# A change to a kernel

A Trainium2 kernel in raw Bass. Each change is traced through the code before it is run; then its result is given, and at the end why.

## The inputs

From the reference program:

~~~python
D_MODEL = 1024
BATCH = 1
SEQ = 256
DEPTH = 2
BRANCH_WIDTH = 512
N_BRANCHES = 3
SWA_Q_HEADS = 8
SWA_KV_HEADS = 2
SWA_GROUP = SWA_Q_HEADS // SWA_KV_HEADS
SWA_HEAD_DIM = BRANCH_WIDTH // SWA_Q_HEADS
WINDOW = 128
N_BUCKETS = 32
MAX_DISTANCE = 128
CONV_CHANNELS = BRANCH_WIDTH
CONV_WIDTH = 31
MLA_HEADS = 8
MLA_Q_RANK = 256
MLA_KV_RANK = 128
MLA_NOPE_DIM = 64
MLA_ROPE_DIM = 32
MLA_V_DIM = BRANCH_WIDTH // MLA_HEADS
ROPE_THETA = 10000.0
Q_BLOCK = 128
D_FF = 4 * D_MODEL
EPS = 1e-6
NEG_INF = -1e30
IN_SPLIT_SIZES = (
    SWA_Q_HEADS * SWA_HEAD_DIM,
    SWA_KV_HEADS * SWA_HEAD_DIM,
    SWA_KV_HEADS * SWA_HEAD_DIM,
    2 * CONV_CHANNELS,
    MLA_Q_RANK,
    MLA_KV_RANK,
    MLA_ROPE_DIM,
    N_BRANCHES * D_MODEL,
)
IN_COLS = sum(IN_SPLIT_SIZES)
IN_SPLIT_POINTS = tuple(sum(IN_SPLIT_SIZES[: i + 1]) for i in range(len(IN_SPLIT_SIZES) - 1))
DEPTH_2 = 1
GRID_W = 64
CTX_LEN = 256
H_RET = 4
RET_DK = 128
RET_DV = 128
RET_W = H_RET * RET_DV
def setup_inputs(seed=0):
    out = dict(first_inputs(seed))
    for name, value in second_inputs(seed + 1).items():
        if name != "x":
            out[name + "_2"] = value
    return out
def setup_inputs(seed=0):
    import zlib
    import numpy as np
    out = dict(_drawn_inputs(seed))
    spreads = {}
    factors = {'swa_sinks': 5.902,
     'g_q_norm': 4.025,
     'g_kv_norm': 3.303,
     'b_conv_ln': 3.579,
     'norm_mix_post_2': 4.203,
     'norm_ffn_post_2': 6.246,
     'gdn_a_log_2': 2.812,
     'ret_gn_w_2': 4.008,
     'gdn_norm_w_2': 4.677}
    for name, (base, spread) in spreads.items():
        noise = np.random.default_rng([zlib.crc32(name.encode()), seed]).standard_normal(out[name].shape)
        drawn = base * np.exp(spread * noise) if base else spread * noise
        out[name] = jnp.asarray(drawn.astype(out[name].dtype))
    for name, factor in factors.items():
        out[name] = (out[name] * factor).astype(out[name].dtype)
    return out
~~~

## The kernel

This version passes the check below. Parts that the changes do not touch are left out, as marked.

~~~python
from contextlib import ExitStack
import numpy as np
import concourse.bass as bass
import concourse.mybir as mybir
ALU = mybir.AluOpType
ACT = mybir.ActivationFunctionType
AX = mybir.AxisListType
F32 = mybir.dt.float32
I32 = mybir.dt.int32
F32R = mybir.dt.float32r
P = 128
D = 1024
T = 256
KT = D // P
LAYERS = 2
# ... lines 16 to 20 left out
FF_TILES = 32
SEG = ((0, 128), (128, 384))
CHUNK = 4096
SLOTS = 4
# ... lines 25 to 44 left out
PLACE_PAIRS = tuple((n, n + 1) for n in range(0, MAIN_RING, 2))
# ... lines 46 to 63 left out
ORDER_OF_UNITS = unit_order()
# ... lines 65 to 68 left out
        for kind, r, _, _ in unit_parts(u):
# ... lines 70 to 80 left out
def piece_places():
    users = [[] for _ in range(MAIN_RING)]
    out = {}
    def last_use(a):
# ... lines 85 to 87 left out
        return 2 * ENTRIES[n][0] + 2 + (kind == "down")
    def other(a):
        return next((sum(pair) - a for pair in PLACE_PAIRS if a in pair), None)
    for n, kind in PIECES:
        if kind == "gate":
            pair = min(PLACE_PAIRS, key=lambda p: (max(last_use(a) for a in p), p))
        if kind == "down":
            place = min(range(MAIN_RING), key=lambda a: (last_use(a), -(last_use(other(a)) if other(a) is not None else 999), a))
        else:
            place = pair[kind == "up"]
# ... lines 98 to 100 left out
PLACE_OF = piece_places()
# ... lines 102 to 128 left out
def tables():
# ... lines 130 to 150 left out
    for n in range(7):
        b = 1 << n
        pair = (i[:, None] // (2 * b)) == (i[None, :] // (2 * b))
        low = pair & ((i[:, None] // b) % 2 == 1) & ((i[None, :] // b) % 2 == 0)
# ... lines 155 to 166 left out
PAIRS = (["q0", "q1", "kv", "cq", "ckv"] + ["u0", "u1", "c_norm", "u2", "u3"]
# ... lines 168 to 170 left out
         + [f"up{i}" for i in range(16)] + [f"down{i}" for i in range(4)])
# ... lines 172 to 174 left out
def at(l, per_layer, n):
    return l * per_layer + n
def build(nc, stream, experts, params_once, params_layer, consts, positions, ctx_t, x_t, small, wt_rows, out):
    with ExitStack() as ctx:
# ... lines 179 to 182 left out
        ps = ctx.enter_context(nc.psum_tensor("ps", [P, 8, 512], F32))
        mem_at = -(-nc.sbuf_base // 32) * 32
        mem = sb("mem", [P, SLOTS * CHUNK + ARENA])
        arena = mem[:, SLOTS * CHUNK:]
        def placed(name, at_, dims, dt=F32R):
            return nc.alloc_sbuf_tensor_at(name, [P, *dims], dt, offset=mem_at + 4 * at_)
# ... lines 189 to 192 left out
        lay_all = sb("lay_all", [P, LAYERS, LP_COLS])
# ... lines 194 to 218 left out
        relu = placed("relu", SLOTS * CHUNK + 22528, [2, 512], F32)
        rot = carve(24568, KT * T // 2)
        stat = carve(25600, 2, T)
        hx = carve(26112, KT, T)
        sq_in = carve(26112, KT, T)
        ARENA_AT = SLOTS * CHUNK
# ... lines 225 to 234 stand in the diff
        def x_gained(l):
            return carve(23552 if l else 6144, KT, T)
        bias_at = -(-nc.sbuf_base // 32) * 32
        bias = sb("bias", [P, HEADS, 384])
        rope_at = -(-nc.sbuf_base // 32) * 32
# ... lines 240 to 269 left out
        landed = [sem(f"chunk_or_expert_landed_{s}") for s in range(SLOTS)]
        used = [sem(f"chunk_used_{s}") for s in range(SLOTS)]
        full = [sem(f"bank_full_{b}") for b in range(2)]
        free = [sem(f"bank_free_{b}") for b in range(2)]
# ... lines 274 to 312 left out
        s_hd = sem("hidden_ready")
        s_hh = sem("hidden_rounded")
        s_wh = sem("weights_rounded_ready")
        s_wl = sem("weights_rest_ready")
        s_wu = sem("weights_half_used")
        s_end = sem("x_ready")
# ... lines 319 to 324 left out
                ins.then_inc(self.s, 1)
                self.eng.wait_ge(self.s, self.n)
            def restart(self):
                self.eng.sem_clear(self.s)
                self.n = 0
        def bank_of(name):
# ... lines 331 to 342 stand in the diff
        LAYER_AT = MOD_CHUNKS
        MIX_AT = MOD_CHUNKS + LAYERS * LAYER_CHUNKS
        MOD_FIRST = 4
        RK, RV, GK, GV, RQ, GQ, MIX_REST = (MIX_AT + c for c in range(7))
        ORDER = [LAYER_AT + c for c in range(LAYERS * LAYER_CHUNKS)]
# ... lines 348 to 350 left out
        S_BANK, T_BANK, Y_BANK = 2, 4, 6
# ... lines 352 to 367 left out
        def copy_bias_tile(act, i):
            act.wait_ge(s_bf, i + 1)
            nc.scalar.copy(bias_tile(i), ps[:, 2 + i, :]).then_inc(s_bc, 1)
# ... lines 371 to 445 left out
        main_at = [PIECE * n for n in range(6)] + [3 * CHUNK + PIECE, SLOTS * CHUNK] + [SLOTS * CHUNK + 4872 + PIECE * n for n in range(4)]
        main_place = [placed(f"expert_main_{n}", a, [PIECE], F32) for n, a in enumerate(main_at)]
        main_pair = {p[0]: placed(f"expert_main_{p[0]}_{p[1]}", main_at[p[0]], [CHUNK], F32) for p in PLACE_PAIRS}
        spare_in = [placed(f"spare_in_{n}", SLOTS * CHUNK + 13064 + CHUNK * n, [CHUNK], F32) for n in range(2)]
        spare_out = [placed(f"spare_out_{n}", SLOTS * CHUNK + a, [PIECE], F32) for n, a in enumerate((21256, 23304))]
        xg = [mem[:, 3 * CHUNK + 1024 * n:3 * CHUNK + 1024 * (n + 1)].rearrange("p (k s) -> p k s", k=KT) for n in range(2)]
        own_slot = placed("own_slot", SLOTS * CHUNK + 2824, [16, P])
        in_unit = placed("in_unit", 3 * CHUNK + 2048, [16, 3, UNITS])
# ... lines 454 to 458 left out
        y_hi = placed("y_rounded", SLOTS * CHUNK + 2824, [D])
        y_lo = placed("y_rest", SLOTS * CHUNK + 3848, [D])
# ... lines 461 to 526 left out
        for i, (q, s) in enumerate(STEPS):
# ... lines 528 to 533 left out
            for n in range(1, 4):
                F2 += [f"U{n}_{g}{d}" for d in range(2)]
# ... lines 536 to 539 left out
                F2 += [f"W0{n}_{g}{d}" for d in range(2)] + ([f"early{3 * i + 1}"] if n == 2 else []) + [f"W1{n}_{g}{d}" for d in range(2)]
                for d in range(2):
                    F2 += ([f"XU{n}_{g}{d}"] if n < 3 else []) + [f"UX{n}_{g}{d}"]
# ... lines 543 to 554 left out
        events = {name: sem(name) for name in (
# ... lines 556 to 559 left out
            "combined", "rows_copied", "rows_stored", "silu_done", "gathered_copied", "hidden_copied", "y_by_scalar",
# ... lines 561 to 570 left out
        main_landed = landed + [sem(f"expert_landed_{n}") for n in range(SLOTS, MAIN_RING)]
        counted = [16 * (NCHUNK // SLOTS) if n < SLOTS else 0 for n in range(MAIN_RING)]
# ... lines 573 to 576 left out
        def main_wait(pe, n, *kinds):
            for kind in kinds:
                place, _, earlier = PLACE_OF[n, kind]
                pe.wait_ge(main_landed[place], counted[place] + 16 * (earlier + 1))
        def in_wait(pe, n):
            if ENTRIES[n][1] == "main":
                main_wait(pe, n, "gate", "up")
# ... lines 584 to 586 left out
        def out_wait(pe, n):
            if ENTRIES[n][1] == "main":
                main_wait(pe, n, "down")
# ... lines 590 to 600 left out
        def main_free(eng, n, kind):
# ... lines 602 to 605 left out
            if used_by == "down":
# ... lines 607 to 629 left out
        def second_tensor(pe):
            pend = [SLOTS - 1]
            chunk_at = [LAYERS * LAYER_CHUNKS]
            ones_m = ones[:, :]
            def mul(o, lhs, rhs, start, stop, **kw):
                mm = nc.tensor.matmul(o, lhs, rhs, start=start, stop=stop, **kw)
                if pend and start and not stop:
                    mm.then_inc(used[pend.pop()], 1)
                return mm
            def take():
                c = chunk_at[0]
                chunk_at[0] += 1
                pe.wait_ge(landed[c % SLOTS], 16 * (c // SLOTS + 1))
                return slot_raw[c % SLOTS][:, :]
            def spent():
                assert not pend
                pend.append((chunk_at[0] - 1) % SLOTS)
            def done(mm, name):
                mm.then_inc(full2[b2(name)], 1)
            def stats(name, src, nk, n, o=0):
                room(pe, name)
                for k in range(nk):
                    mm = mul(bank2(name)[:, o:o + n], ones_m, src(k), k == 0, k == nk - 1)
                done(mm, name)
            def mod_chunk(i):
                w = take().rearrange("p (f k n) -> p k f n", f=4, k=KT)
                room(pe, f"m{i}")
                for k in range(KT):
                    j = k % 4
                    mm = mul(bank2(f"m{i}", 4)[32 * j:32 * j + 32], csil_w[:, k, :], w[:, k], k < 4, k >= 4)
                done(mm, f"m{i}")
                spent()
            def turn_mod(name, first):
                room(pe, name)
                for i in range(first, first + 4):
                    pe.wait_ge(E_("mod_rows"), i + 1)
                    for f in range(4):
                        o = 2 * (4 * (i - first) + f)
                        mm = nc.tensor.matmul(bank2(name)[:, o:o + 2], mod_row(i)[:, f * P:(f + 1) * P], lane[:, 0:2], start=True, stop=True)
                    mm.then_inc(E_("mod_turned"), 1)
                done(nc.tensor.matmul(bank2(name)[:, 64:66], mod_row(first + 3)[:, 0:P], lane[:, 0:2], start=True, stop=True), name)
# ... lines 671 to 676 stand in the diff
            pe.wait_ge(E_("pairs_summed"), 2)
            stats("fin", lambda k: sq_x[:, k, :], 2, T)
            for i in range(1, MOD_FIRST):
                mod_chunk(i)
            pe.wait_ge(E_("pairs_summed"), 3)
            stats("xnorm", lambda k: sq2[:, k, 0:T], 2, T)
            turn_mod("mt0", 0)
            def token_tiles(nm, w, tiles):
                for t in tiles:
# ... lines 686 to 688 left out
                    for k in range(KT):
                        if nm == "rk" and t == 0 and k % 2 == 0:
                            pe.wait_ge(E_("modulated"), k // 2 + 1)
                        mm = mul(bank2(f"{nm}{t}"), hT[:, k, t * P:(t + 1) * P], w[:, k * 512:(k + 1) * 512], k == 0, k == KT - 1)
                    done(mm, f"{nm}{t}")
            def conv_features(nm):
                w = take()
                for h in range(4):
                    room(pe, f"{nm}{h}")
                    for k in range(KT):
                        mm = mul(bank2(f"{nm}{h}"), w[:, (h * KT + k) * P:(h * KT + k + 1) * P], hT[:, k, :], k == 0, k == KT - 1)
                    done(mm, f"{nm}{h}")
                spent()
            def features(names, w, rhs, nk, o=0):
                for i, name in enumerate(names):
                    room(pe, name)
                    for j in range(2):
                        for k in range(nk):
                            a = o + ((2 * i + j) * nk + k) * P
                            mm = mul(bank2(name, 2)[:, j, :], w[:, a:a + P], rhs(k), k == 0, k == nk - 1)
                    done(mm, name)
            def unit_sums(names, src, first):
                for i, name in enumerate(names):
                    pe.wait_ge(E_("unit_squares"), first + i)
# ... lines 713 to 741 left out
            for t in range(4):
                for k in range(KT):
                    mm = mul(bank2("gab")[:, 16 * t:16 * t + 16], hT[:, k, t * P:(t + 1) * P], w_small[:, 16 * k:16 * k + 16], k == 0, k == KT - 1)
# ... lines 745 to 809 left out
            def early(n):
# ... lines 811 to 814 left out
                for k in range(KT):
                    a = ((n % 4) * KT + k) * P
                    mm = mul(bank2(name)[:, 0:T], early_chunk[0][:, a:a + P], xh(k), k == 0, k == KT - 1)
# ... lines 818 to 926 left out
            def squares_part(first):
                def part(k):
                    pe.wait_ge(E_("squares"), first + k // 2)
# ... lines 930 to 941 left out
        def experts_tensor(pe):
# ... lines 943 to 964 left out
            def shared_in(t, first, last):
                main_wait(pe, 0, "gate", "up")
# ... lines 967 to 996 left out
            main_wait(pe, 0, "down")
            pe.wait_ge(E_("hidden_copied"), 2)
# ... lines 999 to 1017 left out
            def rows_of(i, j):
                _, _, first, width = unit_parts(ORDER_OF_UNITS[i])[j]
                return slice(first, first + width)
            def gate_up(i):
                pe.wait_ge(E_("gathered_copied"), 2 * i + 2)
                pe.wait_ge(E_("hidden_copied"), 2 + i)
# ... lines 1024 to 1036 left out
            def down(i):
                pe.wait_ge(E_("hidden_copied"), i + 3)
# ... lines 1039 to 1086 left out
        def second_scalar(act):
            link = Step(act, E_("scalar_step_2"))
            A = nc.scalar.activation
            for i in range(4):
                act.wait_ge(s_end, 4 * (LAYERS - 1) + i + 1)
                A(sq_x[:, 2 * i:2 * i + 2, :], xT[:, 2 * i:2 * i + 2, :], ACT.Square).then_inc(E_("squares"), 1)
            act.wait_ge(s_end, 4 * LAYERS)
            act.dma_start(c2, consts[:, CP_FIRST:]).then_inc(E_("loads2"), 16)
            act.dma_start(w_small, small).then_inc(E_("loads2"), 16)
            def copy_mod(i):
# ... lines 1097 to 1099 left out
                nc.scalar.copy(mod_row(i), bank2(f"m{i}")).then_inc(E_("mod_rows"), 1)
# ... lines 1101 to 1105 left out
            for i in range(4):
                act.wait_ge(E_("x_steps"), i + 1)
                A(sq2[:, 2 * i:2 * i + 2, 0:T], xT[:, 2 * i:2 * i + 2, :], ACT.Square).then_inc(E_("squares"), 1)
# ... lines 1109 to 1138 left out
            def conv_input(name, dst, dims):
                got(act, name)
                nc.scalar.copy(dst, bank2(name, dims)).then_inc(E_("conv_inputs"), 1)
# ... lines 1142 to 1152 left out
            for h in range(4):
                act.wait_ge(E_("convs"), h + 1)
                link(A(gkT[:, h, :], gkT[:, h, :], ACT.Silu))
                A(gkt[:, h, :, :].rearrange("p h d -> p (h d)"), gkT[:, h, :], ACT.Square).then_inc(E_("unit_squares"), 1)
# ... lines 1157 to 1159 left out
            for i in range(2):
                act.wait_ge(E_("convs"), 2 * i + 6)
                link(A(gqT[:, 2 * i:2 * i + 2, :], gqT[:, 2 * i:2 * i + 2, :], ACT.Silu))
                A(gvt[:, i, :, :].rearrange("p (a h) d -> p a (h d)", a=2), gqT[:, 2 * i:2 * i + 2, :], ACT.Square).then_inc(E_("unit_squares"), 1)
# ... lines 1164 to 1323 left out
            for i in range(4):
                got(act, f"wo{i}")
                A(sq_post[:, 2 * i:2 * i + 2, :], bank2(f"wo{i}", 2), ACT.Square, scale=0.5).then_inc(E_("squares"), 1)
            act.wait_ge(E_("mean_squares"), 12)
            A(stat3[:, 0:T], stat3[:, 0:T], ACT.Sqrt).then_inc(E_("roots"), 1)
            for i in range(4):
                act.wait_ge(E_("x_steps"), i + 5)
                A(sq_post[:, 2 * i:2 * i + 2, :], xT[:, 2 * i:2 * i + 2, :], ACT.Square).then_inc(E_("squares"), 1)
# ... lines 1332 to 1339 left out
        def experts_scalar(act, link):
# ... lines 1341 to 1343 left out
            for i in range(4):
                act.wait_ge(E_("turned"), i + 1)
                nc.scalar.copy(rows_in[1 + i // 2][:, 512 * (i % 2):512 * (i % 2) + 512], ps[:, 4 + i, :]).then_inc(E_("rows_copied"), 1)
# ... lines 1347 to 1351 left out
            def copy_hidden(dst, bank, n):
                act.wait_ge(E_("hidden_turned"), n)
                nc.scalar.copy(dst, ps[:, bank, 0:256].rearrange("p (k s) -> p k s", k=2)).then_inc(E_("hidden_copied"), 1)
            for t in range(2):
                copy_hidden(hidT[:, t, :, :], t, t + 1)
            def copy_gathered(i, half):
                act.wait_ge(E_("gathered"), 2 * i + half + 1)
                nc.scalar.copy(xg[i % 2][:, 4 * half:4 * half + 4, :], ps[:, rows_bank(i, half), :].rearrange("p (k s) -> p k s", k=4)).then_inc(E_("gathered_copied"), 1)
            for half in range(2):
                copy_gathered(0, half)
            for i in range(UNITS):
# ... lines 1363 to 1370 left out
                for half in range(2):
# ... lines 1372 to 1374 left out
                    nc.scalar.copy(y_hi[:, 512 * half:512 * half + 512], ps[:, 2 + half, :]).then_inc(E_("y_by_scalar"), 1)
# ... lines 1376 to 1390 left out
        def sync_tail(sp):
            for s in range(SLOTS):
                sp.wait_ge(used[s], NCHUNK // SLOTS + 1)
# ... lines 1394 to 1451 left out
        def second_vector(dve):
            link = Step(dve, E_("vector_step_2"))
            tt, ts, stt = nc.vector.tensor_tensor, nc.vector.tensor_scalar, nc.vector.scalar_tensor_tensor
# ... lines 1455 to 1459 left out
            def sum_pairs(sq, first):
                for i in range(1, 4):
                    dve.wait_ge(E_("squares"), first + i)
# ... lines 1463 to 1882 left out
            def hidden(dst, src, bank, weight, n):
                dve.wait_ge(E_("silu_done"), n)
                if weight is None:
                    tt(dst, src, ps[:, bank, 256:512], ALU.mult).then_inc(E_("expert_hidden_ready"), 1)
                else:
                    stt(dst, src, weight, ps[:, bank, 256:512], ALU.mult, ALU.mult).then_inc(E_("expert_hidden_ready"), 1)
# ... lines 1889 to 1966 left out
            for i in range(UNITS):
# ... lines 1968 to 1972 left out
                for half in range(2):
                    dve.wait_ge(E_("y_by_scalar"), 2 * i + half + 1)
                    o = slice(512 * half, 512 * half + 512)
                    tt(y_lo[:, o], ps[:, 2 + half, :], y_hi[:, o].bitcast(F32), ALU.subtract).then_inc(E_("y_by_vector"), 1)
# ... lines 1977 to 1991 left out
        def _(sp):
# ... lines 1993 to 2000 left out
            for i, chunk in enumerate(ORDER):
                if i == 0:
                    continue
                sp.wait_ge(used[i % SLOTS], i // SLOTS + 1)
                sp.dma_start(slot_raw[i % SLOTS][:, :], stream[chunk]).then_inc(landed[i % SLOTS], 16)
# ... lines 2006 to 2010 left out
        def _(pool):
            spare_loads(pool)
        @block.tensor
        def _(pe):
# ... lines 2015 to 2018 left out
            def mul(o, lhs, rhs, start, stop):
                mm = nc.tensor.matmul(o, lhs, rhs, start=start, stop=stop)
                if pending and start and not stop:
                    mm.then_inc(used[pending.pop()], 1)
                return mm
# ... lines 2024 to 2027 left out
            for l in range(LAYERS):
# ... lines 2029 to 2033 left out
                def done(mm, name, chunk=None):
                    mm.then_inc(full[bank_of(name)], 1)
# ... lines 2036 to 2075 left out
                for i in range(4):
                    if i == 2:
                        pe.wait_ge(s_cq, at(l, 3, 2))
                        wait_free(pe, "c_norm", l)
                        for k in range(2):
                            nc.tensor.matmul(pair("c_norm")[:, 0, :], ones_m, csq[:, k, :], start=(k == 0), stop=(k == 1))
                        done(nc.tensor.matmul(pair("c_norm")[:, 1, :], ones_m, csq[:, 2, :], start=True, stop=True), "c_norm")
# ... lines 2083 to 2101 left out
                for t in range(2):
                    wait_free(pe, f"vup{t}", l)
                    done(nc.tensor.matmul(ps[:, bank_of(f"vup{t}"), :], ckvT[:, 0, t * P:(t + 1) * P],
                                          slot_raw[2][:, 3328:3840], start=True, stop=True), f"vup{t}")
                spent(2)
                def scores(n):
# ... lines 2108 to 2121 left out
                    for t, (a, e) in enumerate(SEG):
                        mm = nc.tensor.matmul(ps[:, S_BANK + n % 2, a:e], q[:, t * P:(t + 1) * P], k[:, 0:e - a], start=True, stop=True)
# ... lines 2124 to 2172 left out
                def conv_mean():
                    pe.wait_ge(s_cv, at(l, 1, 1))
                    wait_free(pe, "conv_mean", l)
                    for k in range(4):
                        mm = mul(pair("conv_mean")[:, 0, :], ones_m, conv[:, k, :], k == 0, k == 3)
                    done(mm, "conv_mean")
                def conv_var():
                    pe.wait_ge(s_cc, at(l, 1, 1))
                    wait_free(pe, "conv_var", l)
                    for k in range(4):
                        mm = mul(pair("conv_var")[:, 0, :], ones_m, upad[:, k, 0:T], k == 0, k == 3)
# ... lines 2184 to 2203 left out
                for i in range(4):
                    c = 14 + i // 2
                    if i % 2 == 0:
                        wait_chunk(pe, l, c)
                    wait_free(pe, f"out{i}", l)
                    for j in range(2):
                        mm = tiles(f"out{i}", c, (i % 2 * 2 + j) * 1024, P, lambda k: merged[:, k, :], KT, j)
# ... lines 2211 to 2227 stand in the diff
                        wait_chunk(pe, l, c)
                    wait_free(pe, f"up{i}", l)
                    for j in range(2):
                        for k in range(KT):
# ... lines 2232 to 2238 stand in the diff
                        spent(c)
                    if i == 3:
                        pe.wait_ge(s_ss, at(l, 2, 2))
                        for k in range(2):
                            mm = mul(ps[:, SUM_BANK, 0:T], ones_m, sq_mlp[:, k, :], k == 0, k == 1)
                        mm.then_inc(s_st, 1)
                for i in range(4):
                    wait_free(pe, f"down{i}", l)
                    for j in range(2):
                        c = 24 + 2 * i + j
# ... lines 2249 to 2257 stand in the diff
            second_tensor(pe)
        def gate_conv(act, l):
            act.wait_ge(s_cv, at(l, 1, 1))
            act.wait_ge(s_cl, at(l, 2, 1))
            nc.scalar.activation(upad[:, :, 0:T], conv[:, :, :], ACT.Square).then_inc(s_cc, 1)
# ... lines 2263 to 2270 left out
        def _(act):
            link = Step(act, a_chain)
            for l in range(LAYERS):
# ... lines 2274 to 2277 left out
                for i in range(4):
                    if l:
                        act.wait_ge(s_end, 4 * (l - 1) + i + 1)
# ... lines 2281 to 2285 left out
                for i in range(4):
                    nc.scalar.activation(sq_in[:, 2 * i:2 * i + 2, :], xT[:, 2 * i:2 * i + 2, :], ACT.Square).then_inc(s_sq, 1)
# ... lines 2288 to 2294 left out
                nc.scalar.copy(kv[:, :, :], pair("kv")).then_inc(free[bank_of("kv")], 1)
# ... lines 2296 to 2299 left out
                nc.scalar.activation(csq[:, 0:2, :], pair("cq"), ACT.Square).then_inc(s_cq, 1)
                nc.scalar.copy(cqT[:, :, :], pair("cq")).then_inc(free[bank_of("cq")], 1)
                wait_full(act, "ckv", l)
                nc.scalar.activation(csq[:, 2, :], pair("ckv")[:, 0, :], ACT.Square).then_inc(s_cq, 1)
                nc.scalar.copy(ckvT[:, 0, :], pair("ckv")[:, 0, :])
                link(nc.scalar.copy(ckvT[64:96, 1, :], pair("ckv")[64:96, 1, :]))
                act.sem_inc(free[bank_of("ckv")], 1)
# ... lines 2307 to 2310 left out
                for i in range(4):
# ... lines 2312 to 2317 left out
                    nc.scalar.activation(tanh_g[:, i % 2, :], pair(f"u{i}")[:, 1, :], ACT.Tanh, scale=0.5).then_inc(s_tg, 1)
# ... lines 2319 to 2323 left out
                for i in range(4):
                    wait_full(act, f"qup{i}", l)
                    link(nc.scalar.copy(qcat[0:96, 2 * i:2 * i + 2, :], pair(f"qup{i}")[0:96]))
                    act.sem_inc(free[bank_of(f"qup{i}")], 1)
                    act.sem_inc(s_up, 1)
                for i in range(2):
                    wait_full(act, f"kup{i}", l)
                    for j in range(2):
                        z = nc.scalar.copy(kcat[0:64, 4 * i + j:4 * i + j + 3:2, :], pair(f"kup{i}")[64 * j:64 * j + 64])
                    link(z)
                    act.sem_inc(free[bank_of(f"kup{i}")], 1)
                    act.sem_inc(s_up, 2)
                for t in range(2):
                    wait_full(act, f"vup{t}", l)
                    link(nc.scalar.copy(vm[:, t, :], ps[:, bank_of(f"vup{t}"), :]))
                    act.sem_inc(free[bank_of(f"vup{t}")], 1)
                    act.sem_inc(s_up, 1)
                gate_at = [0]
                def gate_tanh():
# ... lines 2343 to 2345 left out
                    if g == 11:
                        nc.scalar.activation(gates[:, 2 * g:2 * g + 2, :], pair(f"gate{g}"), ACT.Tanh, scale=0.5).then_inc(free[bank_of(f"gate{g}")], 1)
                    else:
                        nc.scalar.activation(gates[:, 2 * g:2 * g + 2, :], pair(f"gate{g}"), ACT.Tanh, scale=0.5).then_inc(free[bank_of(f"gate{g}")], 1)
# ... lines 2350 to 2357 left out
                def copy_turned(n):
# ... lines 2359 to 2361 left out
                    nc.scalar.copy(pT[:, n % 4, :], ps[:, T_BANK + n % 2, 0:384]).then_inc(s_pt, 1)
                def copy_y(m):
                    act.wait_ge(s_pv, at(l, 16, 2 * m + 2))
                    y = m if m < 4 else 4 + m
                    nc.scalar.copy(yT[:, y, :], ps[:, Y_BANK + m % 2, 0:T]).then_inc(s_y, 1)
# ... lines 2367 to 2379 left out
                def round_half(n):
                    c = 16 + n // 2
                    wait_chunk(act, l, c)
                    if n >= 3:
                        act.wait_ge(s_wu, at(l, 31, n - 2))
                    nc.scalar.copy(w_hi[:, n % 3, :], slot_raw[c % SLOTS][:, (n % 2) * 2048:(n % 2) * 2048 + 2048]).then_inc(s_wh, 1)
# ... lines 2386 to 2388 left out
                for i in range(4):
                    wait_read(act, f"out{i}", l)
                    for k in (2 * i, 2 * i + 1):
                        z = nc.scalar.activation(hm_hi[:, k, :], xT[:, k, :], ACT.Identity, scale=L_(l, "g_mlp", k))
                    z.then_inc(s_hh, 1)
# ... lines 2394 to 2408 stand in the diff
                        nc.scalar.activation(ctx_sq[:, :, :], ctxT, ACT.Square).then_inc(E_("squares"), 1)
                link.restart()
            second_scalar(act)
        @block.vector
        def _(dve):
            link = Step(dve, v_chain)
            tt, ts, stt = nc.vector.tensor_tensor, nc.vector.tensor_scalar, nc.vector.scalar_tensor_tensor
# ... lines 2416 to 2422 left out
            def bias_masks():
# ... lines 2424 to 2428 left out
                tt(delta[:, 8:256], vec[:, rel0 + 8:rel0 + 256], vec[:, rel0:rel0 + 248], ALU.subtract)
# ... lines 2430 to 2436 left out
                link(stt(thr_of[:, :], lane[:, 0:1], -1e30, thr_of[:, :], ALU.mult, ALU.add))
                tt(picked[:, :, :], delta[:, :].rearrange("p (b h) -> p h b", h=HEADS),
                   lane[:, :].rearrange("p (o b) -> p o b", o=1).broadcast_to([P, HEADS, N_BUCKETS]), ALU.mult)
                link(ts(own_q[:, :, :], own_q[:, :, :], thr_of[:, 0:1], None, ALU.subtract))
# ... lines 2441 to 2453 left out
            def angles():
# ... lines 2455 to 2461 left out
                for n in range(2):
# ... lines 2463 to 2467 left out
                    link(stt(R, K, -c1, A, ALU.mult, ALU.add))
                    link(stt(R, K, -c2, R, ALU.mult, ALU.add))
                    link(stt(R, K, -c3, R, ALU.mult, ALU.add))
# ... lines 2471 to 2476 left out
            for l in range(LAYERS):
                ts(half_w[:, :], lay_all[:, l, LP["w_dw"]:LP["w_dw"] + 4 * CONV_W], 0.5, None, ALU.mult)
                def over_tokens(n):
                    return stat[:, 0, :].rearrange("p (o t) -> p o t", o=1).broadcast_to([P, n, T])
# ... lines 2481 to 2483 left out
                def q_scaled(i):
                    wait_full(dve, f"q{i}", l)
                    tt(qT[:, 2 * i:2 * i + 2, :], pair(f"q{i}"), over_tokens(2), ALU.mult).then_inc(free[bank_of(f"q{i}")], 1)
# ... lines 2487 to 2494 left out
                for k in (0, 4):
                    z = tt(hx[:, k:k + 4, :], x_gained(l)[:, k:k + 4, :], over_tokens(4), ALU.mult)
# ... lines 2497 to 2504 left out
                def glu(i):
                    dve.wait_ge(s_tg, at(l, 4, i + 1))
                    stt(upad[:, i, CONV_W - 1:], tanh_g[:, i % 2, :], 1.0, pair(f"u{i}")[:, 0, :], ALU.add, ALU.mult).then_inc(free[bank_of(f"u{i}")], 1)
# ... lines 2508 to 2511 left out
                ts(stat[:, 0, :], pair("c_norm")[:, 0, :], 1.0 / 256, EPS, ALU.mult, ALU.add)
                link(ts(stat[:, 1, :], pair("c_norm")[:, 1, :], 1.0 / 128, EPS, ALU.mult, ALU.add))
                dve.sem_inc(free[bank_of("c_norm")], 1)
                nc.vector.reciprocal(stat[:, :, :], stat[:, :, :]).then_inc(s_var, 1)
                dve.wait_ge(s_std, at(l, 3, 2))
                for k in range(2):
                    stt(cqT[:, k, :], cqT[:, k, :], L_(l, "g_q", k), stat[:, 0, :], ALU.mult, ALU.mult)
                stt(ckvT[:, 0, :], ckvT[:, 0, :], L_(l, "g_kv", 0), stat[:, 1, :], ALU.mult, ALU.mult).then_inc(s_cn, 1)
# ... lines 2520 to 2544 left out
                def conv_steps(n):
                    for k, w in taps[tap_at[0]:tap_at[0] + n]:
# ... lines 2547 to 2550 left out
                        else:
                            z = stt(conv[:, k, :], u, tap, conv[:, k, :], ALU.mult, ALU.add)
# ... lines 2553 to 2555 left out
                def soften(n):
# ... lines 2557 to 2566 left out
                    link(stt(p_, ps[:, S_BANK + n % 2, 0:384], float(scale), m, ALU.mult, ALU.add))
# ... lines 2568 to 2592 left out
                def conv_centre():
                    wait_full(dve, "conv_mean", l)
                    link(ts(stat[:, 0, :], pair("conv_mean")[:, 0, :], 1.0 / 512, None, ALU.mult))
                    dve.sem_inc(free[bank_of("conv_mean")], 1)
                    for k in range(4):
                        z = tt(conv[:, k, :], conv[:, k, :], stat[:, 0, :], ALU.subtract)
                    z.then_inc(s_cl, 1)
                def conv_scale():
                    wait_full(dve, "conv_var", l)
                    link(ts(stat[:, 0, :], pair("conv_var")[:, 0, :], 1.0 / 512, EPS, ALU.mult, ALU.add))
                    dve.sem_inc(free[bank_of("conv_var")], 1)
# ... lines 2604 to 2608 left out
                for b in range(3):
                    n = (0, 2, 1)[b]
                    for i in range(4):
# ... lines 2612 to 2616 left out
                        if b == 0:
                            stt(merged[:, 2 * i:2 * i + 2, :], g, 1.0, pair(name), ALU.add, ALU.mult).then_inc(free[bank_of(name)], 1)
# ... lines 2619 to 2622 left out
                        else:
                            stt(g, g, 1.0, pair(name), ALU.add, ALU.mult).then_inc(free[bank_of(name)], 1)
# ... lines 2625 to 2627 left out
                def rest_half(n):
# ... lines 2629 to 2631 left out
                    tt(slot_lo[c % SLOTS][:, o], slot_raw[c % SLOTS][:, o], w_hi[:, n % 3, :].bitcast(F32), ALU.subtract).then_inc(s_wl, 1)
                for i in range(4):
                    wait_full(dve, f"out{i}", l)
                    xs = xT[:, 2 * i:2 * i + 2, :]
                    stt(xs, pair(f"out{i}"), 0.5, xs, ALU.mult, ALU.add).then_inc(free[bank_of(f"out{i}")], 1)
# ... lines 2637 to 2651 stand in the diff
                        for n in (4, 2):
                            link(tt(sq_mlp[:, 0:n, :], sq_mlp[:, 0:n, :], sq_mlp[:, n:2 * n, :], ALU.add))
                        dve.sem_inc(s_ss, 1)
# ... lines 2655 to 2660 stand in the diff
                    if l == LAYERS - 1 and n == 23:
                        dve.wait_ge(E_("squares"), 1)
                        link(tt(ctx_sums, ctx_sq[:, 0:4, :], ctx_sq[:, 4:8, :], ALU.add))
                        link(tt(ctx_sums[:, 0:2, :], ctx_sums[:, 0:2, :], ctx_sums[:, 2:4, :], ALU.add))
                        dve.sem_inc(E_("pairs_summed"), 1)
                    i = (n - 21) // 4
                    if n in (21, 25, 29, 33):
# ... lines 2668 to 2675 stand in the diff
            second_vector(dve)
def _tiles(w, cols):
    k = w.shape[0] // P
    return w[:, cols].reshape(k, P, -1).transpose(1, 0, 2).reshape(P, -1)
def _chunks(parts):
    out, cur, n = [], [], 0
    for a in parts:
# ... lines 2683 to 2691 left out
def _features(w, first, count, width=P):
    return [_tiles(w, np.arange(first + i * width, first + (i + 1) * width)) for i in range(count)]
def _layer_stream(w_in, w_q_up, w_kv_up, w_branch, w_out, w_up, w_down):
    r = np.arange
    parts = [_tiles(w_in, np.concatenate([r(64 * j, 64 * j + 64), r(64 * (j + 4), 64 * (j + 4) + 64)])) for j in range(4)]
    parts += _features(w_in, 512, 1) + _features(w_in, 640, 1) + _features(w_in, 1792, 2)
# ... lines 2698 to 2704 left out
    rest = _features(w_in, 2208, 24)
    for n in (0, 2, 1):
        rest += _features(w_branch[n], 0, 8)
    rest += _features(w_out, 0, 8) + _features(w_up, 0, 32) + _features(w_down, 0, 8)
    return np.concatenate([_chunks(parts), _chunks(c2), _chunks(u), _chunks(rest)])
def _mix_stream(w_in, w_ret, w_gdn, w_o):
    r = np.arange
    S = 2064
    parts = [_tiles(w_in, r(0, 512)), _tiles(w_in, r(512, 1024))]
    parts += _features(w_in, 1024, 8)
    rest = [_tiles(w_in, r(S, S + 512))]
    rest += _features(w_in, S + 1024, 4) + _features(w_in, S + 512, 4) + _features(w_in, S + 1536, 4)
    rest += _features(w_in, S + 2048, 16)
    rest += _features(w_ret, 0, 8) + _features(w_gdn, 0, 8) + _features(w_o, 0, 8)
    return np.concatenate([_chunks(parts), _chunks(rest)])
# ... lines 2720 to 2723 left out
def arrays_of(i):
    a = {k: np.asarray(v) for k, v in i.items()}
    stream = [_chunks(_features(a["w_mod_2"][0], 0, 48))]
    for l in range(LAYERS):
# ... lines 2728 to 2731 left out
    assert stream.shape[0] == MOD_CHUNKS + LAYERS * LAYER_CHUNKS + MIX_CHUNKS, stream.shape
    gate = np.concatenate([a["w_gate_2"][0], a["w_sh_gate_2"]])
    up = np.concatenate([a["w_up_2"][0], a["w_sh_up_2"]])
    down = np.concatenate([a["w_down_2"][0], a["w_sh_down_2"]])
    n = EXPERTS + 1
    gu = np.stack([gate, up], 1).reshape(n, 2, 8, P, 2, P).transpose(0, 3, 1, 4, 2, 5).reshape(n, P, CHUNK)
    dn = down.reshape(n, 2, P, 8, P).transpose(0, 2, 3, 1, 4).reshape(n, P, 2048)
    experts = np.concatenate([gu, dn], 2)
    lay = np.zeros((P, LAYERS, LP_COLS), np.float32)
    for l in range(LAYERS):
# ... lines 2742 to 2777 left out
~~~

## The check

Each version is built for the chip and then run in the instruction-level simulator with its race detector on. The run must end, and the outputs must be finite and agree with the reference within bounds. A version can fail by a data race, a semaphore race, a deadlock, NaN or inf, wrong values, a read of memory that it has not written, or a refusal by the build. The simulator fills memory that was never written with NaN and refuses most reads of bytes that still belong to an earlier tile.

## Change 1, to the kernel above

~~~diff
--- before.py
+++ after.py
@@ -225,10 +225,10 @@
         slot_raw = [placed(f"slot_{n}", CHUNK * n, [CHUNK], F32) for n in range(SLOTS)]
         slot_lo = [placed(f"slot_{n}_rest", CHUNK * n, [CHUNK]) for n in range(SLOTS)]
         w_hi = placed("weights_rounded", ARENA_AT + 16384, [3, CHUNK // 2])
-        hm_hi = placed("h_mlp_rounded", ARENA_AT + 26112, [KT, T])
-        hm_lo = placed("h_mlp_rest", ARENA_AT + 23552, [KT, T])
-        ff_hi = placed("ff_rounded", ARENA_AT, [FF_TILES, T])
-        ff_lo = placed("ff_rest", ARENA_AT + 8192, [FF_TILES, T])
+        hm = placed("h_mlp_rest_and_rounded", ARENA_AT + 23552, [2, 2560])[:, :, 0:KT * T].rearrange("p o (k t) -> p o k t", k=KT)
+        hm_lo, hm_hi = hm[:, 0], hm[:, 1]
+        ff = placed("ff_rest_and_rounded", ARENA_AT, [2, FF_TILES, T])
+        ff_lo, ff_hi = ff[:, 0], ff[:, 1]
         sq_mlp = carve(14336, KT, T)
         SUM_BANK = 6
         ctx_sq = carve(26112, KT, T)
@@ -331,12 +331,23 @@
             return PAIR_AT[name] % 2
         def pair(name):
             return ps[:, bank_of(name), :].rearrange("p (h t) -> p h t", h=2)
+        def parts(name):
+            b = S_BANK + 2 * bank_of(name)
+            v = ps[:, b:b + 2, :].rearrange("p j (o t) -> p j o t", o=2)
+            return v[:, :, 0, :], v[:, :, 1, :]
         def wait_free(eng, name, l):
             eng.wait_ge(free[bank_of(name)], at(l, BANK_PAIRS, PAIR_AT[name] // 2 + 1))
         def wait_read(eng, name, l):
             eng.wait_ge(free[bank_of(name)], at(l, BANK_PAIRS, PAIR_AT[name] // 2 + 2))
         def wait_full(eng, name, l):
             eng.wait_ge(full[bank_of(name)], at(l, BANK_PAIRS, PAIR_AT[name] // 2 + 1))
+        HIDDEN_COPIES = 4 + 2 * 16 + 3
+        def hidden_copied(l, i):
+            return at(l, HIDDEN_COPIES, 4 + (2 * i + 1 if i < 16 else 17 + i))
+        def hidden_rounded(l, i):
+            return at(l, HIDDEN_COPIES, 4 + 2 * i + 2)
+        def rest_ready(l, i):
+            return at(l, 32, min(2 * i + 3, 32))
         def wait_chunk(pe, l, c):
             pe.wait_ge(landed[c % SLOTS], at(l, 16 * LAYER_CHUNKS // SLOTS, 16 * (c // SLOTS + 1)))
         NCHUNK = MOD_CHUNKS + LAYERS * LAYER_CHUNKS + MIX_CHUNKS
@@ -671,6 +682,7 @@
             for name in ("down2", "down3"):
                 pe.sem_inc(full2[b2(name)], 1)
             pe.wait_ge(s_csil, 1)
+            wait_read(pe, "down2", LAYERS - 1)
             mod_chunk(0)
             pe.wait_ge(E_("pairs_summed"), 1)
             stats("cnorm", lambda k: ctx_sums[:, k, :], 2, T)
@@ -2211,17 +2223,22 @@
                     done(mm, f"out{i}")
                     if i % 2 == 1:
                         spent(c)
-                def three(o, n, k, lo, x_hi, x_lo, start, stop, first):
+                def three(name, j, n, k, lo, x, start, stop, first):
                     pe.wait_ge(s_wl, at(l, 32, n + 1))
                     hi = w_hi[:, n % 3, k * P:(k + 1) * P]
-                    if first:
-                        mul(o, hi, x_hi, start, False)
-                    else:
-                        nc.tensor.matmul(o, hi, x_hi, start=start, stop=False)
-                    mm = nc.tensor.matmul(o, hi, x_lo, start=False, stop=False)
+                    if name == "down3":
+                        o, (x_lo, x_hi) = pair(name)[:, j, :], (x[:, 0, :], x[:, 1, :])
+                        mul(o, hi, x_lo, start, False)
+                        mm = nc.tensor.matmul(o, hi, x_hi, start=False, stop=False)
+                        if first:
+                            mm.then_inc(s_wu, 1)
+                        return nc.tensor.matmul(o, lo, x_hi, start=False, stop=stop)
+                    bank = ps[:, S_BANK + 2 * bank_of(name) + j, :]
+                    mul(bank, hi, x, start, False)
+                    mm = nc.tensor.matmul(bank[:, T:2 * T], lo, x[:, 1, :], start=False, stop=stop)
                     if first and n:
                         mm.then_inc(s_wu, 1)
-                    return nc.tensor.matmul(o, lo, x_hi, start=False, stop=stop)
+                    return mm
                 for i in range(16):
                     c = 16 + i // 2
                     if i % 2 == 0:
@@ -2232,7 +2249,7 @@
                             if i == 0 and j == 0:
                                 pe.wait_ge(s_h, at(l, 5, 2 + k // 2))
                             o = (i % 2 * 2 + j) * 1024 + k * P
-                            mm = three(pair(f"up{i}")[:, j, :], i, j * KT + k, slot_lo[c % SLOTS][:, o:o + P], hm_hi[:, k, :], hm_lo[:, k, :],
+                            mm = three(f"up{i}", j, i, j * KT + k, slot_lo[c % SLOTS][:, o:o + P], hm[:, :, k, :],
                                        k == 0, k == KT - 1, j == 0 and k == 0)
                     done(mm, f"up{i}")
                     if i % 2 == 1:
@@ -2249,9 +2266,9 @@
                         wait_chunk(pe, l, c)
                         for k in range(FF_TILES):
                             if i == 0 and j == 0 and k % 2 == 0:
-                                pe.wait_ge(s_hd, at(l, 16, k // 2 + 1))
-                            mm = three(pair(f"down{i}")[:, j, :], 16 + 4 * i + 2 * j + k // 16, k % 16, slot_lo[c % SLOTS][:, k * P:(k + 1) * P],
-                                       ff_hi[:, k, :], ff_lo[:, k, :], k == 0, k == FF_TILES - 1, k % 16 == 0)
+                                pe.wait_ge(s_hd, rest_ready(l, k // 2))
+                            mm = three(f"down{i}", j, 16 + 4 * i + 2 * j + k // 16, k % 16, slot_lo[c % SLOTS][:, k * P:(k + 1) * P],
+                                       ff[:, :, k, :], k == 0, k == FF_TILES - 1, k % 16 == 0)
                         if j == 1:
                             done(mm, f"down{i}")
                         spent(c)
@@ -2394,15 +2411,25 @@
                 nc.scalar.activation(sq_mlp[:, :, :], xT[:, :, :], ACT.Square).then_inc(s_sq, 1)
                 if l == LAYERS - 1:
                     act.dma_start(ctxT, ctx_t).then_inc(E_("loads2"), 16)
+                def copy_rest(name, i):
+                    wait_full(act, name, l)
+                    rest, _ = parts(name)
+                    nc.scalar.copy(relu[:, i % 2, :].rearrange("p (h t) -> p h t", h=2), rest).then_inc(s_hh, 1)
                 for i in range(16):
-                    wait_full(act, f"up{i}", l)
                     if i >= 2:
-                        act.wait_ge(s_hd, at(l, 16, i - 1))
-                    nc.scalar.activation(relu[:, i % 2, :], ps[:, bank_of(f"up{i}"), :], ACT.Relu).then_inc(free[bank_of(f"up{i}")], 1)
-                    wait_read(act, f"up{i}", l)
-                    nc.scalar.activation(ff_hi[:, 2 * i:2 * i + 2, :], relu[:, i % 2, :].rearrange("p (h t) -> p h t", h=2), ACT.Square).then_inc(s_hh, 1)
+                        act.wait_ge(s_hd, rest_ready(l, i - 2))
+                    copy_rest(f"up{i}", i)
                     round_half(i + 3)
+                    act.wait_ge(s_hd, at(l, 32, 2 * i if i else 1))
+                    nc.scalar.copy(ff_hi[:, 2 * i:2 * i + 2, :], relu[:, i % 2, :].rearrange("p (h t) -> p h t", h=2)).then_inc(s_hh, 1)
                 for n in range(19, 32):
+                    if n in (22, 26, 30):
+                        i = (n - 22) // 4
+                        if i < 2:
+                            act.wait_ge(s_hd, rest_ready(l, 14 + i))
+                        else:
+                            act.wait_ge(s_end, at(l, 4, i - 1))
+                        copy_rest(f"down{i}", i)
                     round_half(n)
                     if l == LAYERS - 1 and n == 21:
                         act.wait_ge(E_("loads2"), 16)
@@ -2637,15 +2664,22 @@
                     if i < 3:
                         rest_half(i)
                     wait_read(dve, f"out{i}", l)
-                    dve.wait_ge(s_hh, at(l, 20, i + 1))
+                    dve.wait_ge(s_hh, at(l, HIDDEN_COPIES, i + 1))
                     for k in (2 * i, 2 * i + 1):
                         z = stt(hm_lo[:, k, :], xT[:, k, :], L_(l, "g_mlp", k), hm_hi[:, k, :].bitcast(F32), ALU.mult, ALU.subtract)
                     z.then_inc(s_h, 1)
+                def rest_hidden(i):
+                    dve.wait_ge(s_hh, hidden_rounded(l, i))
+                    r = relu[:, i % 2, :].rearrange("p (h t) -> p h t", h=2)
+                    tt(ff_lo[:, 2 * i:2 * i + 2, :], r, ff_hi[:, 2 * i:2 * i + 2, :].bitcast(F32), ALU.subtract).then_inc(s_hd, 1)
                 for i in range(16):
-                    dve.wait_ge(s_hh, at(l, 20, 4 + i + 1))
                     r = relu[:, i % 2, :].rearrange("p (h t) -> p h t", h=2)
-                    link(tt(r, r, r, ALU.mult))
-                    tt(ff_lo[:, 2 * i:2 * i + 2, :], r, ff_hi[:, 2 * i:2 * i + 2, :].bitcast(F32), ALU.subtract).then_inc(s_hd, 1)
+                    dve.wait_ge(s_hh, hidden_copied(l, i))
+                    tt(r, r, parts(f"up{i}")[1], ALU.add).then_inc(free[bank_of(f"up{i}")], 1)
+                    wait_read(dve, f"up{i}", l)
+                    stt(r, r, 0.0, r, ALU.max, ALU.mult).then_inc(s_hd, 1)
+                    if i:
+                        rest_hidden(i - 1)
                     rest_half(i + 3)
                     if i == 1:
                         dve.wait_ge(s_sq, at(l, 9, 9))
@@ -2655,6 +2689,7 @@
                     if i == 5:
                         mean_square(2)
                         link(nc.vector.reciprocal(stat[:, 0, :], stat[:, 0, :]))
+                rest_hidden(15)
                 for n in range(19, 34):
                     if n < 32:
                         rest_half(n)
@@ -2668,8 +2703,14 @@
                         wait_full(dve, f"down{i}", l)
                         xs = xT[:, 2 * i:2 * i + 2, :]
                         y = relu[:, i % 2, :].rearrange("p (h t) -> p h t", h=2)
-                        tt(y, pair(f"down{i}"), over_tokens(2), ALU.mult).then_inc(free[bank_of(f"down{i}")], 1)
-                        wait_read(dve, f"down{i}", l)
+                        if i < 3:
+                            dve.wait_ge(s_hh, hidden_copied(l, 16 + i))
+                            tt(y, y, parts(f"down{i}")[1], ALU.add).then_inc(free[bank_of(f"down{i}")], 1)
+                            wait_read(dve, f"down{i}", l)
+                            link(tt(y, y, over_tokens(2), ALU.mult))
+                        else:
+                            tt(y, pair(f"down{i}"), over_tokens(2), ALU.mult).then_inc(free[bank_of(f"down{i}")], 1)
+                            wait_read(dve, f"down{i}", l)
                         tt(xs, xs, y, ALU.add).then_inc(s_end, 1)
                 dve.wait_ge(s_end, at(l, 4, 4))
                 link.restart()
~~~

### Trace

1. The hunks in order.
- `hm` [2, 2560] at ARENA+23552, with views `hm_lo` and `hm_hi`. `ff` [2, 32, 256] at ARENA, with rest first and rounded second (swapped).
- New `parts` (banks 2+2b and 3+2b) and new count helpers for `s_hh` (39 per layer) and `s_hd` (32 per layer).
- `second_tensor`: an extra wait on `free` for down2.
- `three`: one 512-column matmul plus one 256-column matmul per tile; down3 keeps three matmuls in its old bank.
- The up and down calls, and the `s_hd` wait.
- ScalarE: `copy_rest` into `relu`, the rounding copy, and `copy_rest` for down0 to down2.
- VectorE: new `s_hh` targets, add, square, a delayed `rest_hidden`, and an add for down0 to down2.

2. Addresses. `hm_lo` is 23552..25600 and `hm_hi` is 23552+2560 = 26112..28160, both as before. `stat` is 25600..26112, in the gap that `[:, :, 0:KT * T]` skips. The tensor nominally ends at 28672 but neither view accesses the last 512 words. `ff_lo` is 0..8192, `ff_hi` 8192..16384, `w_hi` 16384..22528 and `relu` 22528..23552. These do not overlap.

3. Does `sq_mlp` (14336..16384) now clash with a ScalarE write? It covers `ff_hi` tiles 24..31, first written at i=12. ScalarE waits there for `at(l, 32, 24)`, which is VectorE's square of unit 12. That square came after full(up12), and the ones matmul over `sq_mlp` was issued at up3. The Trainium skill's TensorE page says matmuls complete in program order, so that read is over. VectorE's own sums at i=1 are earlier on its queue. The earliest `ff_hi` write, at i=0, follows full(up0), hence every out matmul and the `merged` and gate work before it. Closed.

4. Arithmetic. The moving operand `hm[:, :, k, :]` is [P, 2, 256], rest then rounded. `mul(bank, hi, x, start, False)` puts hi·rest in columns 0..255 and hi·rounded in 256..511. The second matmul adds lo·rounded to 256..511. `parts` returns (columns 0..255, columns 256..511) over the banks j=0 and 1. The sum is the same three products. `stt(r, r, 0.0, r, ALU.max, ALU.mult)` gives max(r,0)·r, the square of relu. 512 fp32 columns fit one bank.

5. Do the accumulation flags hold? `start` at k=0 clears and overwrites the whole bank; the lo matmul then adds where bits are set. j=0 and j=1 sit in different banks. For down3 both j share a bank, but j=0 is finished when j=1 starts. Columns 0..255 never get stop=True; the Trainium skill's PSUM page says `last_mm` acts like 0x0, so the values hold. Whether the builder minds the flag, or the 2-D output against a [2, 256] input of equal count, is not shown.

6. Bank users. The scores and transposes used 2..5 earlier in the layer, Y used 6 and 7, and SUM_BANK is 6. Scores and turned copies feed y, then `merged`, then out, so up0's and up1's writes to 2..5 are ordered after their readers. up_i and up_{i+1} have opposite parity, so PE fills one pair while the other is read. ScalarE reads up_i before VectorE does: `dve.wait_ge(s_hh, hidden_copied(l, i))`. VectorE's add then raises `free`, so it covers both readers. In the next layer q0 waits for down2's `free` and q1 for down3's; down1's was already waited for by down3's `wait_free`, so banks 2..5 are free before scores.

7. `s_hh`: 4 from `hm_hi`, then copy i = 4+2i+1 and rounding i = 4+2i+2, ending at 36. Then down copies give 37, 38, 39. `hidden_copied(l, 16)` = 4+17+16 = 37. It agrees, and 39 = 4+32+3 per layer.

8. `s_hd`: square0=1, square1=2, rest0=3, square2=4, rest1=5; a middle one: square8=16, rest7=17; last: square15=30, rest14=31, rest15=32. ScalarE waits `2 * i if i else 1`, which matches. `rest_ready(i)` = 2i+3, and 32 for i=15, which matches. PE waits 3 for tiles 0 and 1, up to 32 for tiles 30 and 31.

9. `relu` slots. `copy_rest(i)` for i≥2 waits for rest(i-2), the last VectorE reader of that slot. down0 waits for 31 (rest14, slot 0), down1 for 32 (rest15, slot 1). down2 waits `at(l, 4, 1)`, VectorE's final read of slot 0 for down0. down3 writes slot 1 on VectorE after its own down1 read. In layer 1, i=0 and 1 follow all four `s_end` of layer 0, which ScalarE waits for at the layer's start.
Same-engine reads: the add raises `free` and `wait_read` precedes the square; `rest_hidden` waits for a rounding copy that itself followed the square; the scaling is linked before the `xs` add. Each read-after-write has a wait.

10. Is there a cycle? ScalarE iteration i: rest(i-2), full(up_i), `round_half(i+3)` needing `s_wu` ≥ i+1, then square i. `s_wu` i+1 needs the first tile of half i+1, which needs `free` of up_{i-1} (VectorE iteration i-1) and `rest_half(i+1)` (iteration i-2 or the out loop). Neither needs ScalarE's later work. VectorE iteration i needs copy i and rounding i-1, both already issued.
At i=15, `s_wu` ≥ 16 needs down0's first tile: `free` of up14, rest0 and `rest_half(16)` from iteration 13. It is satisfied. Half 18 needs rest15, which needs rounding 15; that follows `round_half(18)`, whose wait of 16 is already met. `round_half(20)` waits for 18, and `rest_hidden(15)` runs before VectorE's n=19.

11. The down copies. ScalarE before `round_half(22)` waits for full(down0), halves 16..19, all rounded; `rest_half(19)` precedes VectorE's stop at n=21. Before 26: full(down1), halves 20..23, with VectorE able to do rests through 25. Before 30: full(down2), halves 24..27, and s_end 1 from n=21. No cycle appears.

12. `s_wu` and `used`. The increment now sits on the second matmul of half n's first tile; n=1..31 gives 31. It still comes after all of half n-1, so `w_hi[n % 3]` may be reused at n-2. `mul` is now called for every tile but pops only when `start` is true: j=0 k=0 for up chunks (for the one spent at i=3, k=0 of the ones matmul), and k=0 after each `spent` for down. Counts are unchanged.

13. Handover. `wait_read(pe, "down2", LAYERS - 1)` guards banks 2 and 3; down1's banks 4 and 5 were waited for by down3. VectorE releases down2 at n=29, which needs only completed down2 and `copy_rest` on ScalarE, so no hang. down3 keeps its old bank 1, so the `full2`/`room` scheme, left out, covers it as written for that bank. `ctx_sq` at 26112 overwrites `hm_hi` after `s_wu` 19, past every up matmul.

14. New operands: every VectorE instruction has at most one PSUM input, and ScalarE writes fp32 (`relu`) or F32R (`ff_hi`) to SBUF. Left-out lines could still hold an old 16- or 20-based count, but none is printed.

15. Weighing. No printed line gives a fault. The riskiest new access is the reuse of banks 2..5, closed by `free` being raised after both readers and by the added down2 wait. The remaining doubt is the builder's view of the matmul shape and of the half-closed group. A pass is expected.

Verdict before the run: it passes the check (chance of passing: 80 in 100).

### Result

The version passed the check.

## Why change 1 passed

A near version failed with a data race:

~~~text
RaceCondition: Single-core race (core 0)
WRITE(weights_rounded_58) without proper synchronization with prior op READ(weights_rounded_58) which is PE instruction #1206, but this WRITE is only synchronized with PE instructions through #1205.
Prior Instruction I-5566 :  PE Matmult out=[dt.float32@ps_set:[[4096, 128], [1, 512]]] in=[dt.float32r@ff_rest_and_rounded_60_set:[[16384, 128], [8192, 2], [1, 256]], dt.float32r@weights_rounded_58_set+2048:[[6144, 128], [1, 128]]] start_tensor_calc=True stop_tensor_calc=False tile_size=(128, 128) tile_position=(0, 0)  update:S[chunk_used_3]++1
[cut]
~~~

From that version to this one:

~~~diff
--- before.py
+++ after.py
@@ -333,6 +333,6 @@
             return ps[:, bank_of(name), :].rearrange("p (h t) -> p h t", h=2)
         def parts(name):
-            b = bank_of(name)
-            v = ps[:, b:b + 3:2, :].rearrange("p j (o t) -> p j o t", o=2)
+            b = S_BANK + 2 * bank_of(name)
+            v = ps[:, b:b + 2, :].rearrange("p j (o t) -> p j o t", o=2)
             return v[:, :, 0, :], v[:, :, 1, :]
         def wait_free(eng, name, l):
@@ -2227,14 +2227,17 @@
                     pe.wait_ge(s_wl, at(l, 32, n + 1))
                     hi = w_hi[:, n % 3, k * P:(k + 1) * P]
-                    if first and n:
-                        pe.sem_inc(s_wu, 1)
                     if name == "down3":
                         o, (x_lo, x_hi) = pair(name)[:, j, :], (x[:, 0, :], x[:, 1, :])
-                        nc.tensor.matmul(o, hi, x_lo, start=False, stop=False) if not start else mul(o, hi, x_lo, True, False)
-                        nc.tensor.matmul(o, hi, x_hi, start=False, stop=False)
+                        mul(o, hi, x_lo, start, False)
+                        mm = nc.tensor.matmul(o, hi, x_hi, start=False, stop=False)
+                        if first:
+                            mm.then_inc(s_wu, 1)
                         return nc.tensor.matmul(o, lo, x_hi, start=False, stop=stop)
-                    bank = ps[:, bank_of(name) + 2 * j, :]
+                    bank = ps[:, S_BANK + 2 * bank_of(name) + j, :]
                     mul(bank, hi, x, start, False)
-                    return nc.tensor.matmul(bank[:, T:2 * T], lo, x[:, 1, :], start=False, stop=stop)
+                    mm = nc.tensor.matmul(bank[:, T:2 * T], lo, x[:, 1, :], start=False, stop=stop)
+                    if first and n:
+                        mm.then_inc(s_wu, 1)
+                    return mm
                 for i in range(16):
                     c = 16 + i // 2
~~~

The easiest thing to break was the reuse of `w_hi[:, n % 3]`. `round_half(n)` overwrites the slot of half n-3 after `act.wait_ge(s_wu, at(l, 31, n - 2))`. In the passing version increment n-2 rides on a matmul in the first tile of half n-2 (`mm.then_inc(s_wu, 1)`). The Trainium skill's TensorE page says matmuls complete in program order, so all of half n-3 has been read.

The near version used a bare `pe.sem_inc(s_wu, 1)` before that tile. By the skill's PSUM page, a sequencer increment follows dispatch, not completion. The message agrees. Its prior read has offset 2048 (slot 1), a 512-column output, `ff` tile 0, `start_tensor_calc=True` and `chunk_used_3`, which fits half 16, the first tile of down0 after chunk 23. The message names the written tensor, but the writing instruction is cut from the print; it is likely `round_half(19)`, whose wait is 17.

Earlier halves were covered in both versions: `copy_rest(f"up{i}", i)` waits for the bank's `full` before `round_half(i+3)` overwrites half i. That explains "only synchronized ... through #1205", likely up15's last matmul. Down halves have no such wait before 19. The near version's other bank layout shows in the message only as the output at the start of `ps`, bank 0, and not as the tensor in the race; its effect alone was not run.

On a chip. No chip run of this version is shown, and a pass in the simulator leaves that open.

The trace in hindsight. The forecast was right. Step 12 decided it: the `s_wu` increment sits on a matmul after all of half n-1, and 31 increments match `at(l, 31, ...)`. Its order claim is the one the near run tests. The pass settles the doubts in steps 5 and 15 about the [2, 256] moving operand and the group whose columns 0..255 never get stop=True, for the build and simulator only. Step 13 rested on the left-out `room` scheme, step 14 on unprinted counts, and step 6 on parities from a partly printed `PAIRS`.

To carry over. When a change moves a semaphore increment that frees a buffer read by matmuls, check that it is attached to the matmul of the last read or a later one, or that it follows a wait or an explicit drain that covers that read. Check also which uses were protected only by another wait, such as a bank's `full`.
